# A change to a kernel

A Trainium2 kernel in Tile for eight cores. Each change is traced through the code before it is run; then its result is given, and at the end why.

## The inputs

From the reference program:

~~~python
D_MODEL = 1024
BATCH = 1
SEQ = 2048
DEPTH = 1
D_INNER = 2 * D_MODEL
GLA_WIDTH = D_INNER // 2
MLSTM_WIDTH = D_INNER - GLA_WIDTH
GLA_HEADS = 4
GLA_KEY_WIDTH = GLA_WIDTH // 2
GLA_DK = GLA_KEY_WIDTH // GLA_HEADS
GLA_DV = GLA_WIDTH // GLA_HEADS
GLA_GATE_RANK = 16
GLA_GATE_TAU = 16.0
MLSTM_HEADS = 4
MLSTM_DH = MLSTM_WIDTH // MLSTM_HEADS
QKV_BLOCK = 4
QKV_NBLOCKS = MLSTM_WIDTH // QKV_BLOCK
CONV_WIDTH = 4
CHUNK = 64
EPS = 1e-6
SPLIT_SIZES = (GLA_KEY_WIDTH, GLA_KEY_WIDTH, GLA_WIDTH, GLA_WIDTH, GLA_GATE_RANK, MLSTM_WIDTH, MLSTM_WIDTH)
PROJ_WIDTH = sum(SPLIT_SIZES)
kernel_name = "hymba_style_gla_mlstm_hybrid"
_first_inputs = setup_float32
_narrow_inputs = setup_float32
~~~

The reference program's inputs, by name, type and shape, before any split over the cores:

~~~text
x: bfloat16 [1, 2048, 1024]
norm_g: bfloat16 [1024]
w_in: bfloat16 [1024, 5136]
w_gla_gate_up: bfloat16 [16, 512]
b_gla_gate: bfloat16 [512]
gla_norm_g: bfloat16 [4, 256]
conv_w: bfloat16 [4, 1024]
conv_b: bfloat16 [1024]
w_q_m: bfloat16 [256, 4, 4]
w_k_m: bfloat16 [256, 4, 4]
w_v_m: bfloat16 [256, 4, 4]
w_igate: bfloat16 [3072, 4]
b_igate: bfloat16 [4]
w_fgate: bfloat16 [3072, 4]
b_fgate: bfloat16 [4]
mlstm_norm_g: bfloat16 [4, 256]
mlstm_skip: bfloat16 [1024]
w_out: bfloat16 [2048, 1024]
final_norm_g: bfloat16 [1024]
~~~

## The kernel

This version passes the check below. Parts that the changes do not touch are left out, as marked.

~~~python
import contextlib
import numpy as np
import concourse.bass as bass
import concourse.tile as tile
from concourse import mybir
from concourse.libnrt import (
    PhysicalAddress,
    get_dma_mask_from_physical,
    logical_to_physical_core_id,
)
BF = mybir.dt.bfloat16
F32 = mybir.dt.float32
I32 = mybir.dt.int32
ACT = mybir.ActivationFunctionType
OP = mybir.AluOpType
POOL = mybir.EngineType.Pool
GROUPS = [list(range(8))]
T = 1024
NT = 8
EPS = 1e-6
def input_shard_spec():
    return {}
# ... lines 23 to 43 left out
def kernel(tc: tile.TileContext, ins: dict, outs: list) -> None:
# ... lines 45 to 57 left out
    with st:
        P = st.enter_context(tc.sbuf_pool(name="persist", bufs=1))
        W = st.enter_context(tc.sbuf_pool(name="work", bufs=2))
        J = st.enter_context(tc.sbuf_pool(name="junkp", bufs=1))
# ... lines 62 to 65 left out
        PA = ps1.enter_context(tc.psum_pool(name="pa", bufs=4))
        PB = ps1.enter_context(tc.psum_pool(name="pb", bufs=4))
        def bank(dt=F32):
            return PA.tile([128, 512 if dt == F32 else 1024], dt, tag="bank", name="bank")
        def fill(dt=F32):
            return PB.tile([128, 512 if dt == F32 else 1024], dt, tag="fill", name="fill")
        grecv = P.tile([128, 8, 16], F32, name="grecv")
        recvS = P.tile([128, 770], BF, name="recvS")
        orecv = [P.tile([128, 2, 8, 64], BF, name=f"orecv{r}") for r in range(4)]
        xp = [X4.tile([128, 2, 1024], BF, tag="x4", name=f"x{i}") for i in range(2)]
        uT = P.tile([128, 8 * T], BF, name="uT")
        uv = uT[:].rearrange("p (n a k t) -> p n a k t", n=2, a=2, k=8)
        def u512(k, n):
            return uv[:, n, :, k, :]
        def u128(k, t):
            return uv[:, t // 4, (t // 2) % 2, k, (t % 2) * 128 : (t % 2 + 1) * 128]
        wbuf = P.tile([128, 8192], BF, name="wbuf")
        wouts = P.tile([128, 16, 1024], BF, name="wouts")
        own_u = [wouts[:, 4 + 2 * p : 6 + 2 * p, :].rearrange("p a (k t) -> p (a k) t", k=4) for p in range(2)]
        srcs4 = [wouts[:, 4 - 4 * z : 8 - 4 * z, :].rearrange("p r t -> p (r t)").rearrange("p (a k t) -> p a k t", a=2, k=8)
                 for z in range(2)]
        rem = [wouts[:, 2 * p : 2 * p + 2, :].rearrange("p a t -> p (a t)") for p in range(2)]
        yrecv = [wbuf[:].rearrange("p (r d) -> p r d", r=8), uT[:].rearrange("p (r d) -> p r d", r=8)]
        cc = st.enter_context(
            tc.collective(
                replica_groups=GROUPS,
                shared_outs=[grecv[:], recvS[:]] + [o[:] for o in orecv] + [wbuf[:], uT[:], wouts[:, 0:4, :]],
                sems=16,
            )
# ... lines 95 to 99 left out
        ident = P.tile([128, 256], F32, name="ident")
        s.dma_start(out=ident[:], in_=common_d[:, 0:256])
        vecb = P.tile([128, 25], BF, name="vecb")
        s.dma_start(out=vecb[:, 0:8], in_=ins["norm_g"][:].rearrange("(t p) -> p t", p=128))
        halo = T2.tile([3, 1024], BF, tag="t2", name="halo")
        s.dma_start(out=halo[:], in_=x[bass.ds(hf * 1021, 3), :])
        htab = P.tile([128, 9], F32, name="htab_s")
        s.dma_start(out=htab[:], in_=half_d[bass.ds(hf * 128, 128), :])
        def wload(wt, off, n):
            sy.dma_start(out=wt, in_=w_in[:, bass.ds(off, n)].rearrange("(k p) n -> p k n", p=128))
        wxm = P.tile([128, 8, 256], BF, name="wxm")
        wload(wxm[:], 3088 + h * 256, 256)
        ctab = P.tile([128, common_np.shape[1] - 256], F32, name="ctab_s")
# ... lines 113 to 116 left out
        bd4 = P.tile([128, 6, 4], BF, name="bd4")
# ... lines 118 to 124 left out
        wvr = wbuf[:, 0:2176].rearrange("p (k n) -> p k n", k=8)
        wk = wbuf[:, 2176:3200].rearrange("p (k n) -> p k n", k=8)
        wzg = wbuf[:, 3200:5248].rearrange("p (k n) -> p k n", k=8)
        wzm = wbuf[:, 5248:7296].rearrange("p (k n) -> p k n", k=8)
        v.memset(wbuf[:, 7296:8192], 0.0)
        wq = T2.tile([128, 8, 128], BF, tag="t2", name="wq")
        wload(wq[:], h * 128, 128)
        wg4 = P.tile([128, 2, 2, 3, 4], BF, name="wg4")
        for gi, nm in enumerate(("w_igate", "w_fgate")):
# ... lines 134 to 145 left out
        bg = P.tile([128, 2], BF, name="bg")
        for gi, nm in enumerate(("b_igate", "b_fgate")):
            sy.dma_start(out=bg[:, gi : gi + 1], in_=ins[nm][bass.ds(h, 1)].partition_broadcast(128))
        wup = P.tile([16, 128], BF, name="wup")
        sy.dma_start(out=wup[:], in_=ins["w_gla_gate_up"][:, bass.ds(h * 128, 128)])
        fg = P.tile([128, 1024], BF, name="fg")
        def load_late():
            wload(wvr[:, :, 256:272], 3072, 16)
            wload(wvr[:, :, 0:256], 1024 + h * 256, 256)
            wload(wk, 512 + h * 128, 128)
        def load_late2():
            for wt, off in ((wzg, 2048), (wzm, 4112)):
                g.dma_start(out=wt, in_=w_in[:, bass.ds(off + h * 256, 256)].rearrange("(k p) n -> p k n", p=128))
            g.dma_start(out=ctab[:], in_=common_d[:, 256:])
            g.dma_start(out=fg[:], in_=ins["final_norm_g"][:].partition_broadcast(128))
        def load_wouts():
            for q in range(4):
                sy.dma_start(out=wouts[:, q * 4 : q * 4 + 4, :],
                             in_=w_out[q * 512 : (q + 1) * 512, :].rearrange("(k p) n -> p k n", p=128))
        trif = ctab[:, 0:128]
# ... lines 166 to 172 left out
        idb = P.tile([128, 128], BF, name="idb")
        v.tensor_copy(out=idb[:], in_=idf)
        trii = trif.bitcast(I32)
        epsb = P.tile([128, 1], F32, name="epsb")
        v.memset(epsb[:], EPS)
        oneb = P.tile([128, 1], F32, name="oneb")
        v.memset(oneb[:], 1.0)
        zero1 = P.tile([128, 1], F32, name="zero1")
        v.memset(zero1[:], 0.0)
        lnq = P.tile([128, 1], F32, name="lnq")
        v.memset(lnq[:], -0.5 * float(np.log(128.0)))
        nhalf = P.tile([128, 4], F32, name="nhalf")
        v.memset(nhalf[:], -0.5)
        warm = P.tile([128, 1], F32, name="warm")
        s.activation(warm[:], oneb[:], ACT.Sqrt)
        vec = P.tile([128, 25], F32, name="vec")
        v.tensor_copy(out=vec[:, 0:8], in_=vecb[:, 0:8])
        ssq = P.tile([128, 9], F32, name="ssq")
        rstd = P.tile([128, 9], F32, name="rstd")
        hT = P.tile([128, 8, 3], BF, name="hT")
        def rms_stats(dst, src, n, t):
            junk = J.tile([128, 1024], BF, tag=f"junk{t % 2}", name="junk")
            if t % 2 == 0:
                s.activation(junk[0:n, :], src, ACT.Square, scale=1.0 / 32, accum_out=dst)
            else:
                v.scalar_tensor_tensor(out=junk[0:n, :], in0=src, scalar=1.0 / 1024, in1=src,
                                       op0=OP.mult, op1=OP.mult, accum_out=dst)
        def rsq(d):
            g.tensor_tensor(out=d, in0=d, in1=nhalf[0 : d.shape[0], 0 : d.shape[1]], op=OP.pow)
        def rstd_of(dst, src, n=128):
            s.activation(dst, src, ACT.Sqrt, bias=epsb[0:n, :])
            v.reciprocal(out=dst, in_=dst)
        def transposes(p):
            tw = [fill(BF), fill(BF)]
            for kk in range(2):
                for k2 in range(4):
                    for t in range(2):
                        pe.transpose(tw[kk][:, k2 * 256 + t * 128 : k2 * 256 + (t + 1) * 128],
                                     xp[p][:, t, (kk * 4 + k2) * 128 : (kk * 4 + k2 + 1) * 128], idb[:])
            return tw
        def tr_ev(p, tw):
            for k2 in range(4):
                for kk in range(2):
                    k = kk * 4 + k2
                    dst = own_u[p][:, k, :]
                    src = tw[kk][:, k2 * 256 : (k2 + 1) * 256]
                    if kk == 0:
                        s.activation(dst, src, ACT.Copy, scale=vec[:, k : k + 1])
                    else:
                        v.tensor_scalar(out=dst, in0=src, scalar1=vec[:, k : k + 1], scalar2=None, op0=OP.mult)
        own_f = [wouts[:, 4 + 2 * p : 6 + 2 * p, :].rearrange("p a t -> p (a t)") for p in range(2)]
        def share():
            for arm in tc.SwitchCoreId([POOL], n=512):
                rk = arm.logical % 8
                b0 = arm.logical - rk
                me, to = [logical_to_physical_core_id((b0 + i) % 128, arm.node_id_4, trn_type="TRN2") for i in (rk, rk ^ (4 if rk % 2 else 2))]
                pa = PhysicalAddress.from_phys(to)
                for p in range(2):
                    cc.remote_dma(rem[p], own_f[p], remote_sem=cc.sems[14 + p], pid=pa.pnc, routing_id=arm.pa.rid,
                                  dma_engine_mask=get_dma_mask_from_physical(me, to))
                for p in range(2):
                    cc.wait_inc(cc.sems[14 + p], bin(get_dma_mask_from_physical(to, me)).count("1"), acquire=[rem[p]])
        xmT = [P.tile([128, 3 + T], BF, name=f"xmT{t}") for t in range(2)]
        cT = P.tile([128, 2, T], BF, name="cT")
        def stats(p):
            for t in range(2):
                rms_stats(ssq[:, 2 * p + t : 2 * p + t + 1], xp[p][:, t, :], 128, t)
        def norm_x(p):
            rstd_of(rstd[:, 2 * p : 2 * p + 2], ssq[:, 2 * p : 2 * p + 2])
            for t in range(2):
                v.tensor_scalar(out=xp[p][:, t, :], in0=xp[p][:, t, :], scalar1=rstd[:, 2 * p + t : 2 * p + t + 1],
                                scalar2=None, op0=OP.mult)
        def xm_ev(t, off, bk):
            dst = xmT[t][:, bass.ds(off + 3, 512)]
            if t == 0:
                s.copy(dst, bk[:])
            else:
                v.tensor_copy(out=dst, in_=bk[:])
        man = tc.manual_schedule(engines={mybir.EngineType.PE, mybir.EngineType.Activation, mybir.EngineType.DVE, POOL})
        man.__enter__()
        hn = T2.tile([3, 1024], BF, tag="t2", name="hn")
        stats(0)
        norm_x(0)
        stats(1)
        def spin(n):
            bk = bank()
            for _ in range(n):
                pe.matmul(bk[:], wbuf[:, 7296:7424], wbuf[:, 7424:7936], start=True, stop=True)
        spin(11)
        t0 = transposes(0)
        spin(4)
        norm_x(1)
        tr_ev(0, t0)
        tr_ev(1, transposes(1))
        share()
        g.dma_start(out=uT[:, bass.ds(4096 - hl * 4096, 4096)], in_=wouts[:, 0:4, :].rearrange("p a t -> p (a t)"))
        v.memset(wbuf[:, 0:3200:152], 0.0)
        load_late()
        sy.dma_start(out=uT[:, bass.ds(hl * 4096, 4096)], in_=wouts[:, 4:8, :].rearrange("p a t -> p (a t)"))
        load_late2()
        def xm_mm(t, srcs):
            bk = bank()
            for a in range(2):
                for k in range(8):
                    pe.matmul(bk[:, a * 256 : (a + 1) * 256], wxm[:, k, t * 128 : (t + 1) * 128],
                              srcs[a][:, k * 256 : (k + 1) * 256], start=(k == 0), stop=(k == 7))
            return bk
        xl = [xm_mm(t, own_f) for t in range(2)]
        for t in range(2):
            xm_ev(t, hl * 512, xl[t])
        vg = P.tile([128, NT, 272], BF, name="vg")
        hoff = [hl * 512, 512 - hl * 512]
        toff = [hl * 4, 4 - hl * 4]
        def vr_step(z, t):
            vr_ev(z, t, vr_mm(z, t))
        def vr_mm(z, t):
            tw = fill()
            for k in range(8):
                pe.matmul(tw[:, 0:272], srcs4[z][:, t // 2, k, (t % 2) * 128 : (t % 2 + 1) * 128], wvr[:, k, :],
                          start=(k == 0), stop=(k == 7))
            return tw
        def vr_ev(z, t, tw, eng=None):
            dst = vg[:, bass.ds(toff[z] + t, 1), :]
            src = tw[:, 0:272].unsqueeze(1)
            if t % 2 == 0 or eng:
                s.copy(dst, src)
            else:
                v.tensor_copy(out=dst, in_=src)
        qraw = T2.tile([128, T], BF, tag="t2", name="qraw")
        ke = T2.tile([128, T], BF, tag="t2", name="ke")
        kg = P.tile([128, T], BF, name="kg")
        szT = P.tile([128, 4, T], BF, name="szT")
        items = [(wt, 0, "r", dst, z) for wt, dst in ((wq[:], qraw), (wk, kg)) for z in range(2)]
        for n in range(2):
            items += [(wzg if c < 2 else wzm, (c % 2) * 128, "z" if n == 0 or c < 2 else "s", szT[:, c, :], n)
                      for c in range(4)]
        state = {"i": 0, "k": 0, "bk": None, "pend": [], "fill": fill, "ev": 0}
        def ev_one():
            bk, kind, dst, n = state["pend"].pop(0)
            sl = bass.ds(hoff[n], 512) if kind == "r" else slice(n * 512, (n + 1) * 512)
            if kind == "r":
                state["ev"] += 1
                if state["ev"] % 2:
                    s.copy(dst[:, sl], bk[:])
                else:
                    v.tensor_copy(out=dst[:, sl], in_=bk[:])
            elif kind == "s":
                s.activation(dst[:, sl], bk[:], ACT.Silu)
            else:
                state["ev"] += 1
                if state["ev"] % 2:
                    s.copy(dst[:, sl], bk[:])
                else:
                    v.tensor_copy(out=dst[:, sl], in_=bk[:])
        def F(m):
            while m > 0 and state["i"] < len(items):
                wt, col, kind, dst, n = items[state["i"]]
                if state["k"] == 0:
                    state["bk"] = state["fill"]()
                k = state["k"]
                pe.matmul(state["bk"][:], wt[:, k, col : col + 128],
                          srcs4[n][:, :, k, :] if kind == "r" else u512(k, n),
                          start=(k == 0), stop=(k == 7))
                state["k"] += 1
                m -= 1
                if state["k"] == 8:
                    state["pend"].append((state["bk"], kind, dst, n))
                    state["k"] = 0
                    state["i"] += 1
        rms_stats(ssq[0:3, 8:9], halo[:], 3, 0)
        rstd_of(rstd[0:3, 8:9], ssq[0:3, 8:9], 3)
        v.tensor_scalar(out=hn[:], in0=halo[:], scalar1=rstd[0:3, 8:9], scalar2=flag[0:3, :],
                        op0=OP.mult, op1=OP.mult)
        s.activation(warm[:], oneb[:], ACT.Silu)
        F(8)
        ev_one()
        hb = fill(BF)
        for k in range(8):
            pe.transpose(hb[:, k * 4 : k * 4 + 3], hn[:, k * 128 : (k + 1) * 128], idb[0:3, 0:3])
        v.tensor_tensor(out=hT[:], in0=hb[:, 0:32].rearrange("p (k c) -> p k c", c=4)[:, :, 0:3],
                        in1=vec[:, 0:8].unsqueeze(2).to_broadcast([128, 8, 3]), op=OP.mult)
        v.tensor_copy(out=vec[:, 8:18], in_=vecb[:, 8:18])
        dg = P.tile([128, 2, 4, 128], BF, name="dg")
        for t in range(2):
            for k in range(4):
                v.tensor_scalar(out=dg[:, t, k, :], in0=idb[:], scalar1=vec[:, 8 + t * 4 + k : 9 + t * 4 + k],
                                scalar2=None, op0=OP.mult)
        bd = P.tile([128, 6, 128], BF, name="bd")
        for q in range(6):
            v.tensor_tensor(
                out=bd[:, q, :].rearrange("p (n e) -> p n e", e=4),
                in0=blkf.rearrange("p (n e) -> p n e", e=4),
                in1=bd4[:, q, :].unsqueeze(1).to_broadcast([128, 32, 4]), op=OP.mult)
        xr = {1: xm_mm(1, rem)}
        hps = fill()
# ... lines 368 to 376 left out
        def conv(n, t):
# ... lines 378 to 382 left out
            else:
                bk = F4.tile([128, 512], F32, tag="f4", name="cv")
# ... lines 385 to 395 left out
        bdt = T2.tile([128, 1024], BF, tag="t2", name="bdt")
        s.copy(bdt[:, 0:768], bdt_ps[:, 0:768])
        conv(1, 1)
        conv(0, 0)
        conv(1, 0)
        tw0 = vr_mm(0, 0)
        vr_ev(0, 0, tw0)
        conv(0, 1)
        s.activation(warm[:], oneb[:], ACT.Softplus)
        v.tensor_copy(out=vec[:, 18:25], in_=vecb[:, 18:25])
        nbg = P.tile([128, 1], F32, name="nbg")
        v.tensor_scalar(out=nbg[:], in0=vecb[:, 24:25], scalar1=-1.0, scalar2=None, op0=OP.mult)
        def bdq(q):
            return bdt[:, q * 128 : (q + 1) * 128]
        wg_ps = fill()
        for t in range(2):
            pe.matmul(wg_ps[:, t * 8 : t * 8 + 8], bdq(t), wg4[:, :, t, 0, :], start=True, stop=False)
            pe.matmul(wg_ps[:, t * 8 : t * 8 + 8], bdq(2 + t), wg4[:, :, t, 1, :], start=False, stop=True)
            pe.matmul(wg_ps[:, 16 + t * 8 : 24 + t * 8], bdq(4 + t), wg4[:, :, t, 2, :], start=True, stop=True)
        for t in range(2):
            pe.matmul(wg_ps[:, 128 + t * 128 : 256 + t * 128], bdq(2 + t), bdq(t), start=True, stop=True)
        wgc = P.tile([128, 32], BF, name="wgc")
        v.tensor_copy(out=wgc[:], in_=wg_ps[:, 0:32])
        kq = P.tile([128, 2, 128], BF, name="kq")
        v.tensor_scalar(out=kq[:].rearrange("p t c -> p (t c)"), in0=wg_ps[:, 128:384], scalar1=1.0 / 16,
                        scalar2=None, op0=OP.mult)
        vr_step(0, 1)
        gps = bank()
        for c in range(NT):
            gsl = gps[:, c * 8 : c * 8 + 8]
            for t in range(2):
                pe.matmul(gsl, cT[:, t, c * 128 : (c + 1) * 128], wgc[:, t * 8 : t * 8 + 8], start=(t == 0), stop=False)
            for t in range(2):
                pe.matmul(gsl, xmT[t][:, 3 + c * 128 : 3 + (c + 1) * 128], wgc[:, 16 + t * 8 : 24 + t * 8],
                          start=False, stop=(t == 1))
        gpart = P.tile([128, 4, 2, 8, 2], F32, name="gpart")
        for a in range(2):
            v.tensor_copy(out=gpart[:, :, a, :, :],
                          in_=gps[:, 0:64].rearrange("p (c q e) -> p e c q", c=8, q=2))
        inc = cc.remote_dma_broadcast_einops(
            grecv[:], gpart[:].rearrange("p e a c q -> p (e a c q)"), remote_sem=cc.sems[0],
            rearrange="R p (S q) -> S p R q", sizes={"q": 16})
        cc.wait_inc(cc.sems[0], inc, acquire=[grecv[:]])
        vm = P.tile([128, NT, 257], BF, name="vm")
        g.memset(vm[:, :, 256:257], 1.0)
        stg = J.tile([128, 8, 128], BF, tag="junk0", name="stg")
        g.memset(stg[:], 0.0)
        sc = X4.tile([128, 2, T], BF, tag="x4", name="sc")
        for c in range(2):
            g.tensor_scalar(out=sc[:, c, :], in0=cT[:, c, :], scalar1=vec[:, 18 + c : 19 + c], scalar2=None, op0=OP.mult)
        def vm_step(t2):
            bk = fill()
            for t in (0, 1):
                tt = t2 * 2 + t
                for c in range(2):
                    pe.matmul(bk[:, t * 256 + c * 128 : t * 256 + (c + 1) * 128],
                              xmT[c][:, 3 + tt * 128 : 3 + (tt + 1) * 128], bd[:, 4 + c, :], start=True, stop=True)
            s.copy(vm[:, t2 * 2 : t2 * 2 + 2, 0:256], bk[:].rearrange("p (t e) -> p t e", t=2))
        for t in range(4):
            vm_step(t)
        vr_step(0, 2)
        vr_step(0, 3)
        vr_step(1, 0)
        vr_step(1, 1)
        tw2 = vr_mm(1, 2)
        gsum = P.tile([128, 2, 8, 2], F32, name="gsum")
        v.tensor_reduce(out=gsum[:].rearrange("p a c q -> p (a c q)"),
                        in_=grecv[:].rearrange("p (e a) j -> p (a j) e", a=2),
                        axis=mybir.AxisListType.X, op=OP.add)
        ia = P.tile([128, 16], F32, name="ia")
        lm = P.tile([128, 16], F32, name="lm")
        gsv = gsum[:].rearrange("p a c q -> p (a c) q")
        v.tensor_scalar(out=lm[:], in0=gsv[:, :, 1], scalar1=bg[:, 1:2], scalar2=None, op0=OP.add)
        v.tensor_scalar(out=ia[:], in0=gsv[:, :, 0], scalar1=bg[:, 0:1], scalar2=None, op0=OP.add)
        s.activation(lm[:], lm[:], ACT.Softplus, scale=-1.0)
        vr_ev(1, 2, tw2)
        bps = bank()
        pe.matmul(bps[:, 0:16], trif, lm[:], start=True, stop=True)
        pe.matmul(bps[:, 16:32], onesf, lm[:], start=True, stop=True)
        vr_ev(1, 3, vr_mm(1, 3), True)
        tot = P.tile([128, 16], F32, name="tot")
        v.tensor_copy(out=tot[:], in_=bps[:, 16:32])
        inc_ = P.tile([128, 16], F32, name="inc_")
        v.tensor_tensor_scan(out=inc_[:], data0=tot[:], data1=zero1[:].to_broadcast([128, 16]), initial=0.0,
                             op0=OP.add, op1=OP.add)
        Bt = P.tile([128, 16], F32, name="Bt")
        v.tensor_tensor(out=inc_[:], in0=inc_[:], in1=tot[:], op=OP.subtract)
        v.tensor_tensor(out=Bt[:], in0=bps[:, 0:16], in1=inc_[:], op=OP.add)
        gt = P.tile([128, 16], F32, name="gt")
        v.tensor_tensor(out=gt[:], in0=ia[:], in1=Bt[:], op=OP.add)
        gtp = bank()
        pe.transpose(gtp[0:16, 0:128], gt[:], idf)
        rps = bank(BF)
        for t in range(NT):
            pe.transpose(rps[0:16, t * 128 : (t + 1) * 128], vg[:, t, 256:272], idb[:])
        F(4)
        cm = P.tile([16, 128], F32, name="cm")
        gT = P.tile([16, 128], F32, name="gT")
        v.tensor_copy(out=gT[:], in_=gtp[0:16, 0:128])
        v.tensor_tensor_scan(out=cm[:], data0=gT[:], data1=gT[:], initial=-1e30, op0=OP.max, op1=OP.max)
        dgm = P.tile([16, 16], F32, name="dgm")
        v.tensor_scalar(out=dgm[:], in0=idf[0:16, 0:16], scalar1=cm[:, 127:128], scalar2=None, op0=OP.mult)
        rT = T2.tile([16, T], BF, tag="t2", name="rT")
        v.tensor_copy(out=rT[:], in_=rps[0:16, :])
        cps = bank()
        pe.matmul(cps[0:16, 0:16], onesf[0:16, 0:16], dgm[:], start=True, stop=True)
        L = F4.tile([128, T], F32, tag="f4", name="L")
        Sp = F4.tile([128, T], F32, tag="f4", name="Sp")
        for n in range(2):
            sl = slice(n * 512, (n + 1) * 512)
            zp = bank()
            pe.matmul(zp[:], wup[:], rT[:, sl], start=True, stop=True)
            s.activation(L[:, sl], zp[:], ACT.Softplus, scale=-1.0, bias=nbg[:])
        s.activation(warm[:], oneb[:], ACT.Exp)
        F(8)
        state["ev"] = 2
        ev_one()
        def scan(n):
            sl = slice(n * 512, (n + 1) * 512)
            v.tensor_tensor_scan(out=Sp[:, sl], data0=L[:, sl], data1=zero1[:].to_broadcast([128, 512]),
                                 initial=0.0 if n == 0 else Sp[:, 511:512], op0=OP.add, op1=OP.add)
        off = P.tile([16, 16], F32, name="off")
        v.tensor_tensor(out=off[:], in0=cps[0:16, 0:16], in1=cmask, op=OP.add)
        om = P.tile([16, 1], F32, name="om")
        v.tensor_reduce(out=om[:], in_=off[:], axis=mybir.AxisListType.X, op=OP.max)
        Mx = P.tile([16, 128], F32, name="Mx")
        v.tensor_scalar(out=Mx[:], in0=cm[:], scalar1=om[:], scalar2=0.0, op0=OP.max, op1=OP.max)
        mtp = bank()
        pe.transpose(mtp[:, 0:16], Mx[:], idf[0:16, 0:16])
        pe.matmul(mtp[:, 16:17], sel7, Mx[:, 127:128], start=True, stop=True)
        mb = [bank(), bank()]
        for c in range(8):
            pe.matmul(mb[c // 4][:, (c % 4) * 128 : (c % 4 + 1) * 128],
                      htab[0:16, 1 + c : 2 + c].to_broadcast([16, 128]), Mx[:], start=True, stop=True)
        scan(0)
        scan(1)
        state["ev"] = 2
        nM = F4.tile([128, 8, 128], F32, tag="f4", name="nM")
        for n in range(2):
            s.copy(nM[:, n * 4 : n * 4 + 4, :].rearrange("p c t -> p (c t)"), mb[n][:])
        F(8)
        mt = P.tile([128, 16], F32, name="mt")
        v.tensor_tensor(out=mt[:], in0=mtp[:, 0:16], in1=Bt[:], op=OP.subtract)
        Mp = P.tile([128, 9], F32, name="Mp")
        v.tensor_scalar(out=Mp[:, 0:1], in0=mtp[:, 16:17], scalar1=flag, scalar2=None, op0=OP.mult)
        Sp3 = Sp[:].rearrange("p (c t) -> p c t", t=128)
        rf = P.tile([128, 9], F32, name="rf")
        v.tensor_copy(out=rf[:, 0:8], in_=Sp3[:, :, 63])
        v.tensor_copy(out=rf[:, 8:9], in_=Sp[:, T - 1 : T])
        eg2 = P.tile([128, 16], F32, name="eg2")
        v.tensor_tensor(out=eg2[:, 0:8], in0=rf[:, 0:8], in1=rf[:, 1:9], op=OP.subtract)
        v.tensor_scalar(out=eg2[:, 8:16], in0=rf[:, 0:8], scalar1=-1.0, scalar2=None, op0=OP.mult)
        df = F4.tile([128, T], F32, tag="f4", name="df")
        v.tensor_tensor(out=df[:].rearrange("p (c t) -> p c t", t=128), in0=Sp3,
                        in1=rf[:, 0:8].unsqueeze(2).to_broadcast([128, 8, 128]), op=OP.subtract)
        s.activation(ke[:], df[:], ACT.Exp, scale=1.0 / 16)
        s.activation(eg2[:], eg2[:], ACT.Exp, scale=1.0 / 16)
        state["ev"] = 2
        ev_one()
        F(4)
        eg = eg2[:, 0:8]
        injg = eg2[:, 8:16]
        v.tensor_copy(out=Mp[:, 1:9], in_=nM[:, :, 127])
        def own(name, src):
            d = P.tile([128, 8], F32, name=name + "d")
            o = P.tile([128, 8], F32, name=name)
            v.tensor_tensor(out=d[:], in0=src[:, 8:16], in1=src[:, 0:8], op=OP.subtract)
            v.scalar_tensor_tensor(out=o[:], in0=d[:], scalar=flag, in1=src[:, 0:8], op0=OP.mult, op1=OP.add)
            return o
        gow = own("gow", gt)
        mow = own("mow", mt)
        mex = P.tile([128, 3, 8], F32, name="mex")
        v.tensor_tensor(out=mex[:, 0, :], in0=gow[:], in1=Mp[:, 1:9], op=OP.subtract)
        v.tensor_tensor(out=mex[:, 1, :], in0=Mp[:, 0:8], in1=Mp[:, 1:9], op=OP.subtract)
        v.tensor_scalar(out=mex[:, 2, :], in0=mow[:], scalar1=-2.0,
                        scalar2=float(np.log(EPS)), op0=OP.mult, op1=OP.add)
        s.activation(mex[:], mex[:], ACT.Exp)
        wkx = mex[:, 0, :]
        dec = mex[:, 1, :]
        enm = mex[:, 2, :]
        wi = F4.tile([128, 8, 128], F32, tag="f4", name="wi")
        g.tensor_tensor(out=wi[:], in0=nM[:], in1=Mp[:, 0:8].unsqueeze(2).to_broadcast([128, 8, 128]), op=OP.subtract)
        state["ev"] = 2
        ev_one()
        v.memset(wouts[:, 0:16:4, 0:1], 0.0)
        load_wouts()
        v.tensor_tensor(out=kg[:], in0=kg[:], in1=ke[:], op=OP.mult)
        ktk = T2.tile([128, T], BF, tag="t2", name="ktk")
        E = F4.tile([128, 8, 128], F32, tag="f4", name="E")
        def e_step(e):
            v.scalar_tensor_tensor(out=E[:, e, :], in0=nM[:, e, :], scalar=gow[:, e : e + 1], in1=pbias,
                                   op0=OP.subtract, op1=OP.max)
        for e in range(4):
            e_step(e)
        kps = bank(BF)
        for c in range(8):
            pe.transpose(kps[:, c * 128 : (c + 1) * 128], kg[:, c * 128 : (c + 1) * 128], idb[:])
        s.copy(ktk[:], kps[:])
        Q = P.tile([128, 2, 256], F32, name="Q")
        Rb = P.tile([128, 8, 256], BF, name="Rb")
        sendS = P.tile([128, 770], BF, name="sendS")
        C = P.tile([128, 2, 2, 257], F32, name="C")
        Cb = P.tile([128, 8, 2, 257], BF, name="Cb")
        def km_step(c):
            bk = bank()
            for d in range(2):
                pe.matmul(bk[:, d * 128 : (d + 1) * 128], cT[:, d, c * 128 : (c + 1) * 128], kq[:, d, :],
                          start=True, stop=True)
            km = W.tile([128, 256], BF, tag="km", name="km")
            s.activation(km[:], bk[:, 0:256], ACT.Copy, scale=wkx[:, c : c + 1])
            return km
        def gla_state(c):
            bk = bank()
            pe.matmul(bk[:, 0:256], ktk[:, c * 128 : (c + 1) * 128], vg[:, c, 0:256], start=True, stop=True)
            if c == 0:
                v.tensor_copy(out=Q[:, 0, :], in_=bk[:, 0:256])
            else:
                v.scalar_tensor_tensor(out=Q[:, c % 2, :], in0=Q[:, (c - 1) % 2, :], scalar=eg[:, c - 1 : c],
                                       in1=bk[:, 0:256], op0=OP.mult, op1=OP.add)
            s.activation(Rb[:, c + 1, :] if c < 7 else sendS[:, 0:256], Q[:, c % 2, :], ACT.Copy,
                         scale=eg[:, c : c + 1])
        def ml_state(c, km):
            for d in range(2):
                bk = bank()
                pe.matmul(bk[:, 0:257], km[:, d * 128 : (d + 1) * 128], vm[:, c, :], start=True, stop=True)
                nx = (c + 1) % 2
                if c == 0:
                    v.tensor_copy(out=C[:, nx, d, :], in_=bk[:, 0:257])
                else:
                    dst = C[:, nx, d, :] if c < 7 else sendS[:, 256 + d * 257 : 256 + (d + 1) * 257]
                    v.scalar_tensor_tensor(out=dst, in0=C[:, c % 2, d, :], scalar=dec[:, c : c + 1],
                                           in1=bk[:, 0:257], op0=OP.mult, op1=OP.add)
                if c < 7:
                    if d == 0:
                        g.tensor_copy(out=Cb[:, c + 1, d, :], in_=C[:, nx, d, :])
                    else:
                        s.copy(Cb[:, c + 1, d, :], C[:, nx, d, :])
        kmT = X4.tile([128, 2, T], BF, tag="x4", name="kmT")
        def kmT_step(j):
            d, n = j // 2, j % 2
            tw = bank()
            pe.matmul(tw[:], kq[:, d, :], cT[:, d, n * 512 : (n + 1) * 512], start=True, stop=True)
            dst = kmT[:, d, n * 512 : (n + 1) * 512]
            if j % 2:
                v.tensor_copy(out=dst, in_=tw[:])
            else:
                s.copy(dst, tw[:])
        qe = T2.tile([128, T], BF, tag="t2", name="qe")
        wib = T2.tile([128, T], BF, tag="t2", name="wib")
        wib2 = T2.tile([128, T], BF, tag="t2", name="wib2")
        qgi = T2.tile([128, T], BF, tag="t2", name="qgi")
        Eb = J.tile([128, 8, 128], BF, tag="junk1", name="Eb")
        qg = P.tile([128, T], BF, name="qg")
        qw = X4.tile([128, 2, T], BF, tag="x4", name="qw")
        qwi = X4.tile([128, 2, T], BF, tag="x4", name="qwi")
        def loop_extra(c):
            if c == 0:
                s.activation(wib[:], wi[:].rearrange("p c t -> p (c t)"), ACT.Exp, scale=-1.0)
            elif c == 2:
                s.activation(wib2[:], nM[:].rearrange("p c t -> p (c t)"), ACT.Exp, scale=-1.0, bias=Mp[:, 0:1])
            elif c == 4:
                s.activation(qe[:], df[:], ACT.Exp, scale=-1.0 / 16, bias=lnq[:])
            if c in (1, 2):
                g.tensor_tensor(out=qw[:, c - 1, :], in0=cT[:, c - 1, :], in1=wib[:], op=OP.mult)
            if c in (4, 5):
                g.tensor_tensor(out=qwi[:, c - 4, :], in0=cT[:, c - 4, :], in1=wib2[:], op=OP.mult)
            if c in (0, 2, 4, 6):
                e_step(4 + c // 2)
            if c == 5:
                v.tensor_tensor(out=qg[:], in0=qraw[:], in1=qe[:], op=OP.mult)
        def qgi_step(q):
            v.tensor_scalar(out=qgi[:, q * 128 : (q + 1) * 128], in0=qg[:, q * 128 : (q + 1) * 128],
                            scalar1=injg[:, q : q + 1], scalar2=None, op0=OP.mult)
        kms = km_step(0)
        F(4)
        for c in range(8):
            gla_state(c)
            nkm = km_step(c + 1) if c < 7 else None
            F(2)
            ml_state(c, kms)
            kms = nkm
            if len(state["pend"]) > 1 or c % 2 == 1:
                if state["pend"]:
                    ev_one()
            F(2)
            loop_extra(c)
        rs = cc.sems[1]
        for arm in tc.SwitchCoreId([POOL], n=512):
            ph = logical_to_physical_core_id((arm.logical ^ 1) % 128, arm.node_id_4, trn_type="TRN2")
            pa = PhysicalAddress.from_phys(ph)
            cc.remote_dma(recvS[:], sendS[:], remote_sem=rs, pid=pa.pnc, routing_id=arm.pa.rid,
                          dma_engine_mask=0xFFFF)
        cc.wait_inc(rs, 16, acquire=[recvS[:]])
        for j in range(4):
            kmT_step(j)
        F((8 - state["k"]) % 8)
        s.activation(Eb[:], E[:], ACT.Exp, scale=-1.0)
        while state["pend"]:
            state["ev"] = 1
            ev_one()
        def silu_z(c, n):
            sl = slice(n * 512, (n + 1) * 512)
            s.activation(szT[:, c : c + 2, sl], szT[:, c : c + 2, sl], ACT.Silu)
        xres = P.tile([128, 2, 1024], BF, name="xres")
        for r in range(2):
            for a in range(2):
                sy.dma_start(out=xres[a * 64 : (a + 1) * 64, r, :],
                             in_=x[bass.ds(pid * 64 + (a * 1024 + r * 512), 64), :])
        ini = P.tile([128, 770], BF, name="ini")
        ps1.close()
        PT = st.enter_context(tc.psum_pool(name="pt", bufs=1))
        PZ = st.enter_context(tc.psum_pool(name="pz", bufs=1))
        PO = st.enter_context(tc.psum_pool(name="po", bufs=4))
        PC = st.enter_context(tc.psum_pool(name="pc", bufs=2))
        oT = [T2.tile([128, 2, 512], BF, tag="t2", name=f"oT{r}") for r in range(4)]
        def fill2():
            return PC.tile([128, 512], F32, tag="acc", name="accf")
        yout = [None, None]
        state["fill"] = fill2
        def cs(c):
            return slice(c * 128, (c + 1) * 128)
        def spair():
            return PZ.tile([128, 2, 128], F32, tag="sp", name="sp")
        def gla_a(pr):
            c0 = pr * 2
            sp = spair()
            for i in range(2):
                pe.matmul(sp[:, i, :], kg[:, cs(c0 + i)], qg[:, cs(c0 + i)], start=True, stop=True)
            v.copy_predicated(out=stg[:, c0 : c0 + 2, :], mask=trii.unsqueeze(1).to_broadcast([128, 2, 128]),
                              data=sp[:])
            return None
        def gla_b(pr, sm):
            c0 = pr * 2
            og = PO.tile([128, 512], F32, tag="o", name="og")
            for i in range(2):
                o_ = og[:, i * 256 : (i + 1) * 256]
                pe.matmul(o_, stg[:, c0 + i, :], vg[:, c0 + i, 0:256], start=True, stop=False)
                if c0 + i:
                    pe.matmul(o_, qg[:, cs(c0 + i)], Rb[:, c0 + i, :], start=False, stop=False)
                pe.matmul(o_, qgi[:, cs(c0 + i)], ini[:, 0:256], start=False, stop=True)
            return [og[:, 0:256], og[:, 256:512]]
        def gla_q(pr, views):
            ss = W.tile([128, 2], F32, tag="ssg", name="ssg")
            for i in range(2):
                j1 = W.tile([128, 256], BF, tag="j1", name="j1")
                s.activation(j1[:], views[i], ACT.Square, scale=1.0 / 16, accum_out=ss[:, i : i + 1])
            return ss, None
        def gla_r(pr, ss, dn):
            v.tensor_scalar(out=ss[:], in0=ss[:], scalar1=EPS, scalar2=None, op0=OP.add)
            rsq(ss[:])
        def on_step(views, ss):
            on = W.tile([128, 2, 256], BF, tag="on", name="on")
            for i in range(2):
                s.activation(on[:, i, :], views[i][:, 0:256], ACT.Copy, scale=ss[:, i : i + 1])
            return on
        def tr_step(on):
            tp = PT.tile([128, 512], BF, tag="tp", name="tp")
            for e in range(2):
                for i in range(2):
                    pe.transpose(tp[:, (e * 2 + i) * 128 : (e * 2 + i + 1) * 128], on[:, i, e * 128 : (e + 1) * 128], idb[:])
            return tp
        def gla_c(pr, tp):
            c0 = pr * 2
            r, o2 = pr // 2, (pr % 2) * 256
            for e in range(2):
                v.scalar_tensor_tensor(out=oT[r][:, e, o2 : o2 + 256], in0=tp[:, e * 256 : (e + 1) * 256],
                                       scalar=vec[:, 22 + e : 23 + e], in1=szT[:, e, c0 * 128 : c0 * 128 + 256],
                                       op0=OP.mult, op1=OP.mult)
            if pr % 2 == 1:
                exchange(r)
        def ml_a(pr):
            c0 = pr * 2
            sp = spair()
            for i in range(2):
                for d in range(2):
                    pe.matmul(sp[:, i, :], kmT[:, d, cs(c0 + i)], cT[:, d, cs(c0 + i)], start=(d == 0), stop=(d == 1))
            sm = W.tile([128, 2, 128], BF, tag="sm", name="sm")
            v.tensor_tensor(out=sm[:], in0=sp[:], in1=Eb[:, c0 : c0 + 2, :], op=OP.mult)
            return sm
        def ml_b(pr, sm):
            c0 = pr * 2
            views = []
            for i in range(2):
                c = c0 + i
                omm = PO.tile([128, 512], F32, tag="o", name="om")
                pe.matmul(omm[:, 0:257], sm[:, i, :], vm[:, c, :], start=True, stop=False)
                for d in range(2):
                    if c:
# ... lines 784 to 789 left out
        def ml_q(pr, views):
            ss = W.tile([128, 2], F32, tag="ssm", name="ssm")
            dn = W.tile([128, 2], F32, tag="dn", name="dn")
            for i in range(2):
                s.activation(dn[:, i : i + 1], views[i][:, 256:257], ACT.Square, scale=float(EPS ** 0.5))
                j1 = W.tile([128, 256], BF, tag="j1", name="j1")
                s.activation(j1[:], views[i][:, 0:256], ACT.Square, scale=1.0 / 16, accum_out=ss[:, i : i + 1])
            return ss, dn
        def ml_r(pr, ss, dn):
            c0 = pr * 2
            for i in range(2):
                v.scalar_tensor_tensor(out=ss[:, i : i + 1], in0=dn[:, i : i + 1], scalar=enm[:, c0 + i : c0 + i + 1],
                                       in1=ss[:, i : i + 1], op0=OP.max, op1=OP.add)
            rsq(ss[:])
        def ml_c(pr, tp):
            c0 = pr * 2
            r, o2 = pr // 2, (pr % 2) * 256
            tmp = W.tile([128, 2, 256], BF, tag="tmp", name="tmp")
            tsl = slice(c0 * 128, c0 * 128 + 256)
            for e in range(2):
                v.scalar_tensor_tensor(out=tmp[:, e, :], in0=tp[:, e * 256 : (e + 1) * 256],
                                       scalar=vec[:, 20 + e : 21 + e], in1=sc[:, e, tsl], op0=OP.mult, op1=OP.add)
            v.tensor_tensor(out=oT[2 + r][:, :, o2 : o2 + 256], in0=tmp[:], in1=szT[:, 2:4, tsl], op=OP.mult)
            if pr % 2 == 1:
                exchange(2 + r)
        def exchange(q):
            rs = cc.sems[2 + q]
            inc = cc.remote_dma_broadcast_einops(
                orecv[q][:], oT[q][:], remote_sem=rs, rearrange="R p c (S t) -> S p c R t", sizes={"t": 64})
            cc.wait_inc(rs, inc, acquire=[orecv[q][:]])
        def part(acc, q, n, start, stop):
            for hh in range(4):
                for c in range(2):
                    row = (q // 2) * 8 + hh * 2 + c
                    pe.matmul(acc[:], orecv[q][:, c, 2 * hh : 2 * hh + 2, :].rearrange("p a t -> p (a t)"),
                              wouts[:, row, n * 512 : (n + 1) * 512],
                              start=(start and hh == 0 and c == 0), stop=(stop and hh == 3 and c == 1))
        accs, yf, ysv = {}, [None, None], [None, None]
        def outg(r, n, late=False):
            if late:
                accs[r, n] = PO.tile([128, 512], F32, tag="o", name="acco")
            else:
                accs[r, n] = PC.tile([128, 512], F32, tag="acc", name="acc")
            part(accs[r, n], r, n, True, False)
            pe.matmul(accs[r, n][:], idb[:], xres[:, r, n * 512 : (n + 1) * 512], start=False, stop=False)
        def outm(r, n):
            if n == 0:
                yf[r] = F4.tile([128, 1024], F32, tag="f4", name=f"yf{r}")
                ysv[r] = P.tile([128, 4], F32, name=f"ys{r}")
            sl = slice(n * 512, (n + 1) * 512)
            acc = accs[r, n]
            part(acc, 2 + r, n, False, True)
            jj = W.tile([128, 512], BF, tag="jj", name="jj")
            s.activation(jj[:], acc[:], ACT.Square, scale=1.0 / 32, accum_out=ysv[r][:, n : n + 1])
            v.tensor_tensor(out=yf[r][:, sl], in0=acc[:], in1=fg[:, sl], op=OP.mult)
        glist = [(q, n) for q in (0, 2) for n in range(2)]
        gst = {"i": 0, "k": 0}
        def G(m):
            while m > 0 and gst["i"] < 4:
                q, n = glist[gst["i"]]
                if (0, n) not in accs:
                    accs[0, n] = PC.tile([128, 512], F32, tag="acc", name="acc")
                hh, c = gst["k"] // 2, gst["k"] % 2
                row = (q // 2) * 8 + gst["k"]
                pe.matmul(accs[0, n][:], orecv[q][:, c, 2 * hh : 2 * hh + 2, :].rearrange("p a t -> p (a t)"),
                          wouts[:, row, n * 512 : (n + 1) * 512],
                          start=(q == 0 and gst["k"] == 0), stop=(q == 2 and gst["k"] == 7))
                gst["k"] += 1
# ... lines 858 to 861 left out
        def outy0(n):
            sl = slice(n * 512, (n + 1) * 512)
            if n == 0:
                yf[0] = F4.tile([128, 1024], F32, tag="f4", name="yf0")
                ysv[0] = P.tile([128, 4], F32, name="ys0")
                accs["y"] = F4.tile([128, 1024], F32, tag="f4", name="y0")
            y = accs["y"]
            v.tensor_tensor(out=y[:, sl], in0=accs[0, n][:], in1=xres[:, 0, sl], op=OP.add)
            jj = W.tile([128, 512], BF, tag="jj", name="jj")
            s.activation(jj[:], y[:, sl], ACT.Square, scale=1.0 / 32, accum_out=ysv[0][:, n : n + 1])
            g.tensor_tensor(out=yf[0][:, sl], in0=y[:, sl], in1=fg[:, sl], op=OP.mult)
        def outn(r):
            ys = ysv[r]
            yo = T2.tile([128, 1024], BF, tag="t2", name=f"yout{r}")
            v.scalar_tensor_tensor(out=ys[:, 2:3], in0=ys[:, 0:1], scalar=EPS, in1=ys[:, 1:2], op0=OP.add, op1=OP.add)
            g.tensor_tensor(out=ys[:, 3:4], in0=ys[:, 2:3], in1=nhalf[:, 0:1], op=OP.pow)
            s.activation(yo[:, 0:512], yf[r][:, 0:512], ACT.Copy, scale=ys[:, 3:4])
            v.tensor_scalar(out=yo[:, 512:1024], in0=yf[r][:, 512:1024], scalar1=ys[:, 3:4], scalar2=None, op0=OP.mult)
            yout[r] = yo
# ... lines 881 to 896 left out
        def own_rows(r):
            for a in range(2):
                row = a * 1024 + r * 512
                sy.dma_start(out=out[row : row + 64, :], in_=yout[r][a * 64 : (a + 1) * 64, :])
        def store_q(r, q):
            row = (q // 2) * 1024 + r * 512
            sy.dma_start(
                out=out[row + 64 : row + 512, :].rearrange("(c b t) d -> b t c d", b=2, t=32)[q % 2],
                in_=yrecv[r][q * 32 : (q + 1) * 32, 1:8, :])
        units = [("g", 0), ("g", 1), ("m", 0), ("m", 1), ("g", 2), ("g", 3), ("m", 2), ("m", 3)]
        sms, vs, qs = {}, {}, {}
        NU = 8
        def A(u):
            k, p = units[u]
            sms[u] = gla_a(p) if k == "g" else ml_a(p)
        def B(u):
            k, p = units[u]
            vs[u] = (gla_b if k == "g" else ml_b)(p, sms[u])
            qs[u] = (gla_q if k == "g" else ml_q)(p, vs[u])
        def Rr(u):
            k, p = units[u]
            (gla_r if k == "g" else ml_r)(p, *qs[u])
# ... lines 919 to 928 left out
        for u in range(NU):
# ... lines 930 to 936 left out
            if u == 0:
                ev_one()
            F((4, 4, 4, 4, 0, 0, 0, 0)[u])
            G((0, 0, 0, 0, 6, 7, 3, 3)[u])
# ... lines 941 to 945 left out
            if u in (1, 3):
                ev_one()
            if u == 3:
                silu_z(0, 1)
# ... lines 950 to 954 left out
        gather(0, 4)
        outg(1, 0, True)
        outg(1, 1, True)
        outm(1, 0)
        outm(1, 1)
        outn(1)
        gather(1, 4)
        with tc.manual_schedule(engines={mybir.EngineType.SP}):
            own_rows(0)
            sync = P.tile([1, 2], BF, name="sync")
# ... lines 965 to 972 left out
~~~

## The check

Each version is built for the chip and then run in the instruction-level simulator with its race detector on. The run must end, and the outputs must be finite and agree with the reference within bounds. A version can fail by a data race, a semaphore race, a deadlock, NaN or inf, wrong values, a read of memory that it has not written, or a refusal by the build. The simulator fills memory that was never written with NaN and refuses most reads of bytes that still belong to an earlier tile. Tile gives a tile its slot at its first write; tiles of one tag take their slots in the order in which the code first writes them, while other ready work may be reordered; a deadlock over slots is found when the kernel is built.

## Change 1, to the kernel above

~~~diff
--- before.py
+++ after.py
@@ -302,7 +302,7 @@
         ke = T2.tile([128, T], BF, tag="t2", name="ke")
         kg = P.tile([128, T], BF, name="kg")
         szT = P.tile([128, 4, T], BF, name="szT")
-        items = [(wt, 0, "r", dst, z) for wt, dst in ((wq[:], qraw), (wk, kg)) for z in range(2)]
+        items = [(wt, 0, "r", dst, z) for wt, dst, z in ((wq[:], qraw, 0), (wk, kg, 0), (wk, kg, 1), (wq[:], qraw, 1))]
         for n in range(2):
             items += [(wzg if c < 2 else wzm, (c % 2) * 128, "z" if n == 0 or c < 2 else "s", szT[:, c, :], n)
                       for c in range(4)]
@@ -456,7 +456,7 @@
         vr_step(0, 2)
         vr_step(0, 3)
         vr_step(1, 0)
-        vr_step(1, 1)
+        vr_ev(1, 1, vr_mm(1, 1), True)
         tw2 = vr_mm(1, 2)
         gsum = P.tile([128, 2, 8, 2], F32, name="gsum")
         v.tensor_reduce(out=gsum[:].rearrange("p a c q -> p (a c q)"),
@@ -485,10 +485,10 @@
         v.tensor_tensor(out=gt[:], in0=ia[:], in1=Bt[:], op=OP.add)
         gtp = bank()
         pe.transpose(gtp[0:16, 0:128], gt[:], idf)
+        F(4)
         rps = bank(BF)
         for t in range(NT):
             pe.transpose(rps[0:16, t * 128 : (t + 1) * 128], vg[:, t, 256:272], idb[:])
-        F(4)
         cm = P.tile([16, 128], F32, name="cm")
         gT = P.tile([16, 128], F32, name="gT")
         v.tensor_copy(out=gT[:], in_=gtp[0:16, 0:128])
@@ -496,7 +496,7 @@
         dgm = P.tile([16, 16], F32, name="dgm")
         v.tensor_scalar(out=dgm[:], in0=idf[0:16, 0:16], scalar1=cm[:, 127:128], scalar2=None, op0=OP.mult)
         rT = T2.tile([16, T], BF, tag="t2", name="rT")
-        v.tensor_copy(out=rT[:], in_=rps[0:16, :])
+        s.copy(rT[:], rps[0:16, :])
         cps = bank()
         pe.matmul(cps[0:16, 0:16], onesf[0:16, 0:16], dgm[:], start=True, stop=True)
         L = F4.tile([128, T], F32, tag="f4", name="L")
@@ -507,9 +507,6 @@
             pe.matmul(zp[:], wup[:], rT[:, sl], start=True, stop=True)
             s.activation(L[:, sl], zp[:], ACT.Softplus, scale=-1.0, bias=nbg[:])
         s.activation(warm[:], oneb[:], ACT.Exp)
-        F(8)
-        state["ev"] = 2
-        ev_one()
         def scan(n):
             sl = slice(n * 512, (n + 1) * 512)
             v.tensor_tensor_scan(out=Sp[:, sl], data0=L[:, sl], data1=zero1[:].to_broadcast([128, 512]),
@@ -531,9 +528,11 @@
         scan(1)
         state["ev"] = 2
         nM = F4.tile([128, 8, 128], F32, tag="f4", name="nM")
+        F(12)
         for n in range(2):
             s.copy(nM[:, n * 4 : n * 4 + 4, :].rearrange("p c t -> p (c t)"), mb[n][:])
-        F(8)
+        state["ev"] = 2
+        ev_one()
         mt = P.tile([128, 16], F32, name="mt")
         v.tensor_tensor(out=mt[:], in0=mtp[:, 0:16], in1=Bt[:], op=OP.subtract)
         Mp = P.tile([128, 9], F32, name="Mp")
@@ -550,9 +549,6 @@
                         in1=rf[:, 0:8].unsqueeze(2).to_broadcast([128, 8, 128]), op=OP.subtract)
         s.activation(ke[:], df[:], ACT.Exp, scale=1.0 / 16)
         s.activation(eg2[:], eg2[:], ACT.Exp, scale=1.0 / 16)
-        state["ev"] = 2
-        ev_one()
-        F(4)
         eg = eg2[:, 0:8]
         injg = eg2[:, 8:16]
         v.tensor_copy(out=Mp[:, 1:9], in_=nM[:, :, 127])
@@ -577,8 +573,6 @@
         g.tensor_tensor(out=wi[:], in0=nM[:], in1=Mp[:, 0:8].unsqueeze(2).to_broadcast([128, 8, 128]), op=OP.subtract)
         state["ev"] = 2
         ev_one()
-        v.memset(wouts[:, 0:16:4, 0:1], 0.0)
-        load_wouts()
         v.tensor_tensor(out=kg[:], in0=kg[:], in1=ke[:], op=OP.mult)
         ktk = T2.tile([128, T], BF, tag="t2", name="ktk")
         E = F4.tile([128, 8, 128], F32, tag="f4", name="E")
@@ -655,6 +649,9 @@
                 s.activation(wib2[:], nM[:].rearrange("p c t -> p (c t)"), ACT.Exp, scale=-1.0, bias=Mp[:, 0:1])
             elif c == 4:
                 s.activation(qe[:], df[:], ACT.Exp, scale=-1.0 / 16, bias=lnq[:])
+            if c == 2:
+                v.memset(wouts[:, 0:16:4, 0:1], 0.0)
+                load_wouts()
             if c in (1, 2):
                 g.tensor_tensor(out=qw[:, c - 1, :], in0=cT[:, c - 1, :], in1=wib[:], op=OP.mult)
             if c in (4, 5):
@@ -686,13 +683,12 @@
             cc.remote_dma(recvS[:], sendS[:], remote_sem=rs, pid=pa.pnc, routing_id=arm.pa.rid,
                           dma_engine_mask=0xFFFF)
         cc.wait_inc(rs, 16, acquire=[recvS[:]])
+        F(8)
+        while state["pend"]:
+            ev_one()
         for j in range(4):
             kmT_step(j)
-        F((8 - state["k"]) % 8)
         s.activation(Eb[:], E[:], ACT.Exp, scale=-1.0)
-        while state["pend"]:
-            state["ev"] = 1
-            ev_one()
         def silu_z(c, n):
             sl = slice(n * 512, (n + 1) * 512)
             s.activation(szT[:, c : c + 2, sl], szT[:, c : c + 2, sl], ACT.Silu)
~~~

### Trace

1. The hunks, in order.
- `items`: order becomes q0, k0, k1, q1 (destinations qraw, kg, kg, qraw).
- `vr_ev(1, 1, ..., True)`: this copy of a PB bank into vg moves from VectorE to ScalarE.
- `F(4)` moves ahead of `rps`.
- The rT copy moves to ScalarE.
- `F(8)`, `ev_one()` after the Exp warm-up go.
- `F(12)` stands before the nM copies, with an `ev_one()` after them in place of `F(8)`.
- `ev_one()`, `F(4)` after the eg2 activation go.
- The wouts memset and `load_wouts()` move into `loop_extra(2)`.
- After the recvS wait, `F(8)` and the drain of `pend` precede `kmT_step`. `F((8 - state["k"]) % 8)` and the later drain go.

2. Does kg have both halves before `v.tensor_tensor(out=kg[:], in0=kg[:], in1=ke[:]...)`? Printed F calls in the new code: `F(8)` ends item 0, and its `ev_one` writes a qraw half. `F(4)` brings the count to 12, item 1 half done. `F(12)` brings 24, so items 1 and 2 are complete. Two `ev_one()` calls follow, each with ev set to 2 and raised to 3, so `s.copy` writes both kg halves. Both precede the product, and the dependence on kg is tracked. Closed.

3. Does qraw have its second half before `qg`? Item 3 takes `F(4)` after `km_step(0)` and two `F(2)` at c=0, reaching 32. At c=1 `c % 2 == 1` pops it; ev is 3 after step 2's calls, becomes 4, so VectorE copies it. `qg` is formed at c=5. The line `if c == 5` closes it.

4. Does `load_wouts` overwrite item 3's operand? `srcs4[1]` is `wouts[:, 0:4]` and `srcs4[0]` is rows 4 to 7. The last read from them is item 3's at c=0; the load is traced at c=2. The DMAs write bytes PE has read, and Tile tracks that hazard. The memset at rows 0, 4, 8, 12 touches one element in each of the four DMA targets. The first printed readers of the new contents are `G`, `outg` and `outm`, after the loop. Items from 4 on use `u512`, thus uT. Closed.

5. Are the engine swaps legal? `s.copy(rT[:], rps[0:16, :])` reads bf16 from PSUM and writes bf16 to SBUF. ScalarE may read PSUM in any dtype at element alignment, as the Trainium skill's PSUM page states. The vg copy reads fp32 PSUM. Later consumers are matmuls and PE transposes, whose dependences on rT and vg are tracked. Legal.

6. Can slots deadlock at `F(12)`? PB has four banks. All vr banks have been evicted by `vr_ev(1, 3, ...)`. Item 1 holds one bank, item 2 a second. In PA, `gtp, rps, cps, zp` take four, the second zp follows gtp's read, mtp follows the rT copy, and mb[0] follows the read of `cps` by `off`. `F(12)` comes after the mb matmuls on PE and needs no PA bank. No cycle here.

7. What is the accumulation state at `ps1.close()`? Old count: 8+4+8+8+4 = 32 before the loop, `F(4)` gives 36, the loop adds 8×4 = 32 for 68, so k=4, and `F((8 - state["k"]) % 8)` adds 4. That gives 72, nine whole items. New count: 8+4+12 = 24, `F(4)` gives 28, the loop gives 60. Items 0 to 6 are complete and item 7 has k=4. `F(8)` gives 68: item 7 ends, item 8 starts a fresh PB bank with `state["bk"] = state["fill"]()` and stops at k=4.

8. Does the drain deal with item 8? `while state["pend"]` pops finished items only; item 8 is appended at `if state["k"] == 8`. Its bank stays open in `state["bk"]`. Then `ps1.close()` gives up PA and PB, and PT, PZ, PO, PC (1+1+4+2 = 8 banks) take all of PSUM. `state["fill"] = fill2` is consulted only when `state["k"] == 0`, so the next F call continues item 8 in the closed pool's tile, and the later `ev_one` reads that tile. Those bytes may by then belong to a tile of a new pool.

9. Do the remaining calls still finish all twelve items? The table at u = 0 to 3 gives 16. The old total is 72+16 = 88 against 96, yet `if u == 0: ev_one()` needs a pending item before that iteration's F. So a left-out line after the close must call F for at least 8, which makes 96. Under the change 68+8+16 = 92, leaving item 11 at k=4. Item 11 is `szT[:, 3, 512:1024]`; its only writer is its `ev_one`. `ml_c` reads `szT[:, 2:4, tsl]` for pr = 2 and 3, bytes nobody wrote. The Silu passes of `silu_z` at (0, 1) touch only rows 0 and 1.

10. Could an unseen F call before the loop shift the count? Left-out lines stand around hps, in conv and around bdt. A hidden total of 4 would make 72 at the close, and steps 8 and 9 would vanish. The printed counts argue against it: the old `F(8)`, `F(8)`, `F(4)` reach 20, 28 and 32, each finishing an item just before its `ev_one`. The new `F(12)` ends exactly at 24 ahead of two `ev_one` calls. The verdict rests on the printed lines, with that doubt kept.

11. Is the post-loop order otherwise sound? `kmT_step` uses PA banks and writes `kmT`, independent of the drained items. `Eb` reads E after the last `e_step` at c=6. Dropping `state["ev"] = 1` only lets copies alternate between ScalarE and VectorE; both may read fp32 PSUM. Closed.

12. Weighing. Reordering, engine swaps and the moved wouts load hold. The fault is the count: 68 is not a multiple of 8, so half an accumulation crosses `ps1.close()`. First met is the use of a PSUM tile from a closed pool; the build might instead object or find a slot cycle there. Behind it lies the read of the unwritten half of szT's last row, provided the unseen post-close F adds only 8. The likeliest report is a read of memory that belongs to another tile or was never written. A hidden F total of 4 before the loop would make the version pass.

Verdict before the run: it reads memory that it has not written, or goes out of bounds (chance of passing: 42 in 100).

### Result

The version deadlocked.

~~~text
concourse.bass_interp.DeadlockException: Deadlock detected!
Core 0, ins I-3578, BassTilePoolBoundary (release boundary of pool pb) from kernel.py::701 deadlocked waiting for instruction I-3660, InstTensorCopy from kernel.py::324 to complete in instruction I-3578
Core 0, ins I-3586, BassTilePoolBoundary (alloc boundary of pool po) from kernel.py::704 deadlocked waiting for instruction I-3578, BassTilePoolBoundary (release boundary of pool pb) from kernel.py::701 to complete in instruction I-3586
Core 0, ins I-3589, BassTilePoolBoundary (alloc boundary of pool pc) from kernel.py::705 deadlocked waiting for instruction I-3578, BassTilePoolBoundary (release boundary of pool pb) from kernel.py::701 to complete in instruction I-3589
Core 0, ins I-3618, InstMatmult from kernel.py::333 deadlocked waiting for instruction I-3589, BassTilePoolBoundary (alloc boundary of pool pc) from kernel.py::705 to complete in instruction I-3618
Core 0, ins I-3619, InstMatmult from kernel.py::333 deadlocked waiting for instruction I-3589, BassTilePoolBoundary (alloc boundary of pool pc) from kernel.py::705 to complete in instruction I-3619
Core 0, ins I-3619, InstMatmult from kernel.py::333 deadlocked waiting for instruction I-3618, InstMatmult from kernel.py::333 to start in instruction I-3619
Core 0, ins I-3620, InstMatmult from kernel.py::333 deadlocked waiting for instruction I-3619, InstMatmult from kernel.py::333 to start in instruction I-3620
Core 0, ins I-3621, InstMatmult from kernel.py::333 deadlocked 
~~~

## Trying a fix

Steps 7 and 8 found it: 68 calls leave item 8 half done. Its evacuation, the `s.copy` at line 324 (I-3660), follows `ps1.close()` at 701, whose pb release I-3578 awaits it, while pc's I-3589 and the line 333 matmuls await that release. The message is cut. `F(12)` makes 72.

~~~diff
--- before.py
+++ after.py
@@ -684,5 +684,5 @@
                           dma_engine_mask=0xFFFF)
         cc.wait_inc(rs, 16, acquire=[recvS[:]])
-        F(8)
+        F(12)
         while state["pend"]:
             ev_one()
~~~

The printed calls now reach 60 + 12 = 72: items 7 and 8 both end, both are drained, and `k` is 0 at the close, as in the passing version. Two of pb's four banks suffice, since the loop has drained items 3 to 6. The later calls find the old count, so item 11 should finish too. A fault in the moved `load_wouts()` or the engine swaps could still have been hidden by the deadlock, but the printed dependences speak against it. Chance of passing: 88 in 100.

The patched version passed the check.

The run confirms that `F(12)` cures the fault in the check; the patched version was not run on a chip. It adds no order and takes nothing of the change back. "68 calls" is loosely put: 68 counts the matmuls that the `F` calls issue. That item 11 finishes rests on `F` calls in left-out lines; no run tested the moved load or the swaps alone. No other printed place needs mending.

## Why change 1 failed

Tile, as the message bears out, releases a pool only after every access to its tiles, and by default pools opened later over its banks wait for that release. The late copy out is on ScalarE, likely queued behind work that needs those pools; the printed output does not show that edge. Before the change, the removed `F((8 - state["k"]) % 8)` rounded the count up to whole items, and the loop after it drained them before the close.

On a chip. The build stops while the instructions are being ordered, so no program exists and nothing reaches a chip.

The trace in hindsight. Steps 7 and 8 found the place and the right counts. Step 8 then went wrong: "Those bytes may by then belong to a tile of a new pool". It assumed that closing the pool frees the bank while accesses are still to come. Following the later `ev_one` back to `ps1.close()` would have pointed to a deadlock, because PT, PZ, PO and PC fill all eight banks and cannot all open before PB is released.

Step 12 mentioned "a slot cycle" and ranked it below a read of another tile's or unwritten memory without tracing it. Step 10's hidden total of 4 had no support in the printed code, yet it helped pull the chance up to 42; the printed 20, 28 and 32 already matched each old `ev_one`.

Step 9's second fault, 92 of 96 matmuls, was never reached by a run and rests on its reading of the left-out lines. It would follow from the same missing four, and the patched version is back at the old count at the close.

To carry over. When a change redistributes interleaved matmul steps, recount the total at every pool close and check that no accumulation or pending copy out crosses it. A tile still used after its pool closes holds back the release that by default the new pools over its banks wait for, which is a cycle if its later users come behind those pools.
